# A change to a kernel

A Trainium2 kernel in Tile. Each change is traced through the code before it is run; then its result is given, and at the end why.

## The inputs

From the reference program:

~~~python
D_MODEL = 1024
BATCH = 1
SEQ = 256
DEPTH = 2
GRID_W = 64
CTX_LEN = 256
HEAD_DIM = 64
N_MIXERS = 4
GROUP_W = D_MODEL // N_MIXERS
HEADS = GROUP_W // HEAD_DIM
KV_HEADS_A = HEADS // 2
KV_HEADS_D = HEADS // 2
DIFF_DIM = HEAD_DIM // 2
WINDOW = 128
BLOCK_Q = 128
NA_ROWS = 8
NA_COLS = 16
ROPE_BASE = 10000.0
N_EXPERTS = 16
N_EXPERT_GROUPS = 4
EXPERTS_PER_GROUP = N_EXPERTS // N_EXPERT_GROUPS
TOP_K = 2
D_EXPERT = D_MODEL // 2
MOE_BLOCK = 256
ADA_CHUNKS = 6
EPS = 1e-6
NEG = -1e30
F32 = jnp.float32
COL_SIZES = (HEADS * HEAD_DIM, KV_HEADS_A * HEAD_DIM, KV_HEADS_A * HEAD_DIM,
             HEADS * HEAD_DIM, HEADS * HEAD_DIM, HEADS * HEAD_DIM,
             HEADS * 2 * DIFF_DIM, HEADS * 2 * DIFF_DIM, HEADS * HEAD_DIM,
             HEADS * HEAD_DIM, KV_HEADS_D * HEAD_DIM, KV_HEADS_D * HEAD_DIM)
D_IN = sum(COL_SIZES)
kernel_name = "hybrid_headgroup_diffusion_moe_trunk"
_drawn_inputs = setup_inputs
def setup_inputs(seed: int = 0) -> dict:
    key = jax.random.key(seed)
    ks = jax.random.split(key, 23)
    D = D_MODEL
    def nrm(k, shape, s):
        return jax.random.normal(k, shape, jnp.float32) * s
    def gain(k, shape):
        return 1.0 + 0.02 * jax.random.normal(k, shape, jnp.float32)
    return {
        "x": nrm(ks[0], (BATCH, SEQ, D), 1.0),
        "c": nrm(ks[1], (BATCH, D), 1.0),
        "ctx": nrm(ks[2], (BATCH, CTX_LEN, D), 1.0),
        "c_ctx": nrm(ks[3], (D,), 1.0),
        "ada_w": nrm(ks[4], (DEPTH, D, ADA_CHUNKS * D), 0.25 * D ** -0.5),
        "ada_b": nrm(ks[5], (DEPTH, ADA_CHUNKS * D), 0.02),
        "norm_mix_g": gain(ks[6], (DEPTH, D)),
        "norm_ffn_g": gain(ks[7], (DEPTH, D)),
        "w_in": nrm(ks[8], (DEPTH, D, D_IN), D ** -0.5),
        "qk_g_win": gain(ks[9], (DEPTH, 2, HEAD_DIM)),
        "qk_g_na": gain(ks[10], (DEPTH, 2, HEAD_DIM)),
        "qk_g_diff": gain(ks[11], (DEPTH, 2, DIFF_DIM)),
        "qk_g_gqa": gain(ks[12], (DEPTH, 2, HEAD_DIM)),
        "sink_win": nrm(ks[13], (DEPTH, HEADS), 0.5),
        "rpb_na": nrm(ks[14], (DEPTH, HEADS, 2 * NA_ROWS - 1, 2 * NA_COLS - 1), 0.1),
        "lambda_diff": nrm(ks[15], (DEPTH, 4, DIFF_DIM), 0.1),
        "out_gain": gain(ks[16], (DEPTH, D)),
        "w_out": nrm(ks[17], (DEPTH, D, D), D ** -0.5),
        "router_w": nrm(ks[18], (D, N_EXPERTS), D ** -0.5),
        "router_b": nrm(ks[19], (N_EXPERTS,), 0.01),
        "w_gate": nrm(ks[20], (DEPTH, N_EXPERTS, D, D_EXPERT), D ** -0.5),
        "w_up": nrm(ks[21], (DEPTH, N_EXPERTS, D, D_EXPERT), D ** -0.5),
        "w_down": nrm(ks[22], (DEPTH, N_EXPERTS, D_EXPERT, D), D_EXPERT ** -0.5),
    }
def setup_inputs(seed=0):
    import zlib
    import numpy as np
    out = dict(_drawn_inputs(seed))
    spreads = {}
    factors = {'norm_mix_g': 5.553,
     'norm_ffn_g': 3.436,
     'qk_g_win': 8.0,
     'qk_g_na': 8.0,
     'qk_g_diff': 8.0,
     'qk_g_gqa': 8.0,
     'sink_win': 8.0,
     'rpb_na': 6.792,
     'lambda_diff': 4.655,
     'out_gain': 8.0}
    for name, (base, spread) in spreads.items():
        noise = np.random.default_rng([zlib.crc32(name.encode()), seed]).standard_normal(out[name].shape)
        drawn = base * np.exp(spread * noise) if base else spread * noise
        out[name] = __import__('jax').numpy.asarray(drawn.astype(out[name].dtype))
    for name, factor in factors.items():
        out[name] = (out[name] * factor).astype(out[name].dtype)
    return out
~~~

## The kernel

This version passes the check below. Parts that the changes do not touch are left out, as marked.

~~~python
import math
from contextlib import ExitStack, nullcontext
import numpy as np
import concourse.bass as bass
import concourse.tile as tile
from concourse import mybir
from concourse.ap import dram_disjoint_views
from concourse.masks import make_identity
F32 = mybir.dt.float32
F32R = mybir.dt.float32r
F16 = mybir.dt.float16
BF16 = mybir.dt.bfloat16
I32 = mybir.dt.int32
AF = mybir.ActivationFunctionType
OP = mybir.AluOpType
AX = mybir.AxisListType
D = 1024
L = 2
SEQ = 256
CTX = 256
D_IN = 2560
NE = 16
FF = 512
EPS = 1e-6
NEG = -1e30
CAPS = (96, 64)
NA = 3
NC = (0, 5)
ND = 1
NB = ((4, 5, 7, 3, 6, 8, 2, 1, 0), (1, 3, 4, 0, 5, 2, 6, 7, 8))
PK = dict(c=(0, 16), nmg=(16, 16), og=(32, 16), rw=(48, 128), nfg=(176, 16), ab=(192, 16))
PKN = 208
RW = dict(g=(0, 2 * 448), sink=(896, 8), rb=(904, 16), lam=(920, 256))
RWN = 1176
CN = dict(rope=(0, 2 * 192), bm=(384, 64))
CNN = 448
GROUPS = ("C", "B", "A", "D")
CHUNKS = dict(A=("Aq", "Akv"), B=("Bq", "Bk", "Bv"), C=("Cq", "Ck", "Cv"), D=("Dq", "Dkv"))
ADAN = (0, 3, 5, 5, 4, 4, 5, 5, 4, 5)
CH = dict(Aq=0, Akv=256, Bq=512, Bk=768, Bv=1024, Cq=1280, Ck=1536, Cv=1792, Dq=2048, Dkv=2304)
YC = dict(A=0, B=2, C=4, D=6)
def body(tc, a, dbg=None):
    nc = tc.nc
    ctx = ExitStack()
    V, S, G, PE = nc.vector, nc.scalar, nc.gpsimd, nc.tensor
    def pool(name, bufs=1, space=None, stack=None, side=None):
        kw = {} if space is None else dict(space=space)
        if side is not None:
            kw["side"] = side
        return (stack or ctx).enter_context(tc.tile_pool(name=name, bufs=bufs, reuse_waits="tile", **kw))
# ... lines 51 to 53 left out
    ring_a = pool("ring")
    t4k = pool("t4k")
    ps = pool("ps", space=bass.MemoryType.PSUM)
    def psum(tag):
        return ps.tile([128, 512], F32, name=tag, bufs=dict(mm=2, ada=1, tr=2, S=2, o=1)[tag])
    def prefer(l, *by):
        return tc.high_priority(by[l])
    rots = dict()
    def psum_x(tag, l, n):
        if l == 0:
            return psum(tag)
        rots[tag] = rots.get(tag, 0) + 1
        return psum("ada" if rots[tag] % n == 0 else tag)
# ... lines 67 to 73 left out
    def add_ring(pl, tag, order):
        rings[tag] = pl
        for i in range(len(order)):
            pl.tile([128, 2048], F32, name=f"w{tag}{i}", bufs=1)
        slots_free.extend((tag, i) for i in order)
        pump()
    def add_tile(tag, t):
        fixed[tag, 0] = t
        slots_free.append((tag, 0))
        pump()
    def slot(x):
        return fixed[x] if x in fixed else rings[x[0]].tile([128, 2048], F32, name=f"w{x[0]}{x[1]}", bufs=1)
    def drop_ring(tag):
        assert all(x[0] != tag for x in used)
        slots_free[:] = [x for x in slots_free if x[0] != tag]
    def stream(out, in_):
        with tc.issue_after(state["dma"]) if state["dma"] is not None else nullcontext():
            state["dma"] = nc.sync.dma_start(out, in_).ins
# ... lines 92 to 104 left out
    def next_w(nm):
        if not issued:
            pump()
        n, tag, t = issued.pop(0)
        assert n == nm, (n, nm)
        used.append(tag)
        return t
    def done_w(n=1):
        for _ in range(n):
            slots_free.append(used.pop(0))
        pump()
    ada_q = []
    def jobs_ada(n):
        for _ in range(n):
            l, cg, k = ada_q.pop(0)
            jobs.append((f"ada{l}{cg}", 2048, a["ada_w"][l, 128 * k:128 * k + 128, 2048 * cg:2048 * cg + 2048]))
# ... lines 121 to 126 left out
    def job_in(l, nm):
        jobs.append((f"in{l}{nm}", 256, a["w_in"][l, :, CH[nm]:CH[nm] + 256]))
# ... lines 129 to 151 left out
    pk = const.tile([128, PKN], F32, name="pk")
    nc.scalar.dma_start(pk, a["pk"])
    tab = const.tile([128, 2048], F32, name="tab")
    rw, cn, tri = tab[:, 0:RWN], tab[:, RWN:RWN + CNN], tab[:, RWN + CNN:RWN + CNN + 256]
    def pkv(nm):
        o, n = PK[nm]
        return pk[:, o:o + n]
    def rwv(nm):
        o, n = RW[nm]
        return rw[:, o:o + n]
    scr2 = const.tile([128, 2, 8, 32], F32, name="sc")
    sc, rwp = scr2[:, 0], scr2[:, 1]
    V.memset(sc, 0.0)
    e1 = small.tile([128, 16], F32, name="c_e", bufs=1)
# ... lines 166 to 169 left out
    X = {}
    def load_X(p, src, ts, dma):
        xx = p.tile([128, len(ts), D], F32, name=f"x{ts[0]}")
        for i, t in enumerate(ts):
            X[t] = xx[:, i]
            dma(X[t], src[128 * t:128 * t + 128])
        return xx
    ident = const.tile([128, 128], F32, name="ident")
    make_identity(nc, ident)
    identr = const.tile([128, 128], F32R, name="identr")
    V.tensor_copy(identr, ident)
    sel4 = const.tile([128, 16], F32, name="sel4")
# ... lines 182 to 184 left out
    iot = const.tile([128, 128], F32, name="iot")
    G.iota(iot, pattern=[[1, 128]], base=0, channel_multiplier=0, allow_small_or_imprecise_dtypes=True)
    iot1 = const.tile([128, 128], F32, name="iot1")
    G.iota(iot1, pattern=[[1, 128]], base=1, channel_multiplier=0, allow_small_or_imprecise_dtypes=True)
    pcol = const.tile([128, 1], F32, name="pcol")
    G.iota(pcol, pattern=[[1, 1]], base=0, channel_multiplier=1, allow_small_or_imprecise_dtypes=True)
    mhalf = const.tile([128, 32], F32, name="mhalf")
    V.memset(mhalf, -0.5)
    def late_consts():
        C = {}
        C["upper"] = const.tile([128, 128], BF16, name="upper")
        V.tensor_scalar(C["upper"], iot, pcol, None, op0=OP.is_gt)
        C["ones_b"] = const.tile([128, 128], BF16, name="ones_b")
        V.memset(C["ones_b"], 1.0)
        C["ind2"] = const.tile([128, 2], F32, name="ind2")
# ... lines 200 to 202 left out
        C["sel"] = const.tile([128, 4, 128], F32, name="selm")
# ... lines 204 to 211 left out
        half = C["half"] = const.tile([128, 2], F32, name="half")
# ... lines 213 to 215 left out
        for nm, n, b in (("rep64", 64, 0), ("rep32", 32, 64)):
            C[nm] = const.tile([128, 128], F16, name=nm)
# ... lines 218 to 220 left out
        C["offs"] = const.tile([128, 2], F32, name="offs")
        V.memset(C["offs"][:, 0:1], 1024.0)
        V.memset(C["offs"][:, 1:2], 2048.0)
        C["tid"] = const.tile([128, 4, 2], F32, name="tid")
# ... lines 225 to 227 left out
        C["tok"] = const.tile([128, 2], F32, name="tok")
        for t in range(2):
            V.tensor_scalar(C["tok"][:, t:t + 1], pcol, 128.0 * t, None, op0=OP.add)
        C["tie"] = const.tile([128, 4, 4], F32, name="tie")
# ... lines 232 to 238 left out
    def rsqrt(out, x, d, c=1.0):
        V.tensor_scalar(x, x, 1.0 / (d * c * c), EPS / (c * c), op0=OP.mult, op1=OP.add)
        state["pow"] = G.tensor_tensor(out, x, mhalf[:x.shape[0], :x.shape[1]], op=OP.pow).ins
    modT = [const.tile([128, 2, 32], F32, name=f"modT{l}") for l in range(L)]
    amd = dram.tile([32, 512], F32, name="amd")
    acur = {}
    def ada_step(scr):
        l, cg, k = ada_run.pop(0)
        if k == 0:
            acur["p"] = psum("ada")
            ab = acur["b"] = scr.tile([128, 512], F32, name="abr")
# ... lines 250 to 272 left out
    def ada_block(j, scr):
# ... lines 274 to 281 left out
        ab = scr.tile([128, 512], F32, name="abk", bufs=2)
# ... lines 283 to 290 left out
    def mod_row(l, s, which):
        return ((l * 2 + (which - 2) // 2) * 2 + s) * 4 + 2 * (which % 2)
    def bcast(dst, l, s, which, dma=nc.scalar.dma_start):
        r0 = mod_row(l, s, which)
        dma(dst.rearrange("p (r n) -> p r n", r=2), amd[r0:r0 + 2].unsqueeze(0).to_broadcast([128, 2, 512]))
    T = {}
    lamt = const.tile([128, 4], F32, name="lamt")
    GA = dict(Aq=(0, 64), Ak=(64, 64), Dq=(128, 64), Dk=(192, 64), Cq=(256, 32), Ck=(288, 32), Bq=(320, 64), Bk=(384, 64))
    def gv(l, nm):
        o, n = GA[nm]
        return rw[:, 448 * l + o:448 * l + o + n]
# ... lines 302 to 316 left out
    def lambdas(l):
        lam_init = 0.8 - 0.6 * math.exp(-0.3 * l)
        lp = rwv("lam")[:, 128 * l:128 * l + 128].rearrange("p (a b n) -> p a b n", a=2, b=2)
        t = small.tile([128, 2, 32], F32, name="lm", bufs=1)
        V.tensor_mul(t, lp[:, :, 0], lp[:, :, 1])
        V.tensor_reduce(lamt[:, 0:2], t, axis=AX.X, op=OP.add)
        S.activation(lamt[:, 0:2], lamt[:, 0:2], AF.Exp)
        V.tensor_sub(lamt[:, 2:3], lamt[:, 0:1], lamt[:, 1:2])
        V.tensor_scalar(lamt[:, 3:4], lamt[:, 2:3], lam_init, -1.0, op0=OP.add, op1=OP.mult)
        return lam_init
    def stat(t, scr):
        ss = small.tile([128, 2], F32, name="ss")
        junk = scr.tile([128, 512], F32, name="z", bufs=2).bitcast(BF16)
        S.activation(junk, X[t], AF.Square, accum_out=ss[:, 0:1])
        rsqrt(ss[:, 1:2], ss[:, 0:1], D)
        return ss[:, 1:2]
    def make_hT(l, hTh, hTl, scr, ready):
        gs = small.tile([128, 2, 8], F32, name="gs", bufs=1)
        for s in range(2):
            xns = []
            for t in (2 * s, 2 * s + 1):
                ready(t)
                r = stat(t, scr)
                xn = scr.tile([128, D], F32, name="xn", bufs=4)
# ... lines 341 to 345 left out
            for kp in range(4):
                pt = psum("tr").rearrange("p (k t n) -> p k t n", k=2, t=2)
                f = scr.tile([128, 2, 256], F32, name="hfull", bufs=2)
# ... lines 349 to 359 left out
    SC = 0.125
    cnt = dict(ev=0, lo=0)
    def evac(out, in_, every=3):
        cnt["ev"] += 1
        if cnt["ev"] % every == 0:
            V.tensor_copy(out, in_)
        else:
            S.activation(out, in_, AF.Copy)
    def split_w(nm, pl, tag, bufs):
        w = next_w(nm)
        wp = []
        for q in range(4):
            x = pl.tile([128, 2, 2, 256], F32R, name=tag, bufs=bufs)
            r = w[:, 2 * q:2 * q + 2]
            S.activation(x[:, 0], r, AF.Copy)
            cnt["lo"] += 1
            (G if cnt["lo"] % 4 == 0 else V).tensor_sub(x[:, 1], r, x[:, 0].bitcast(F32))
            wp.append(x)
        done_w()
        return wp
    def products(acc, hT, wp, t, ks, first=True, last=True):
        hh, hl = hT
        c = slice(128 * t, 128 * t + 128)
        for k in ks:
            for i, (lh, rh) in enumerate(((hh, 0), (hl, 0), (hh, 1))):
                PE.matmul(acc, lhsT=lh[:, k, c], rhs=wp[k // 2][:, rh, k % 2], start=first and k == 0 and i == 0,
                          stop=last and k == 7 and i == 2)
    def begin(hT, scr, ws):
        hTh, hTl = hT
        gs = small.tile([128, 2, 8], F32, name="gs", bufs=1)
        xns = []
        def norm(t):
            r = stat(t, scr)
            xn = scr.tile([128, D], F32, name="xn", bufs=4)
            V.tensor_scalar(xn, X[t], r, None, op0=OP.mult)
            xns.append(xn)
# ... lines 396 to 399 left out
        for kp in range(4):
# ... lines 401 to 407 left out
            for s in range(2):
                pt = psum("tr").rearrange("p (k t n) -> p k t n", k=2, t=2)
                f = scr.tile([128, 2, 256], F32, name="hfull", bufs=2)
# ... lines 411 to 426 left out
    class Mixer:
        def __init__(self, l, need_ctx, lam_init):
            self.l, self.need_ctx, self.lam_init = l, need_ctx, lam_init
            self.Vt, self.q, self.k, self.yT = {}, {}, {}, {}
            self.nq = 512 if need_ctx else 256
            self.pending = []
# ... lines 433 to 451 left out
        def flush(self):
            while self.pending:
                self.pending.pop(0)()
        def heads(self, nm, g, nh, d, rope, isq, v=None):
            l, stg = self.l, self.stg
            tiles = list(range(4)) if (not isq or self.need_ctx) else [0, 1]
            W = nh * d
# ... lines 459 to 462 left out
            dst = [self.st.tile([128, 4, nq], F32R, name=tag, bufs=self.nst[tag]) for _ in range(units // 4)]
            def done(t, acc):
                u = stg.tile([128, 256], F32, name="u", bufs=6 if self.need_ctx else 4)[:, :W]
                S.activation(u, acc[:, :W], AF.Copy)
                sq = stg.tile([128, 256], F32, name="sq", bufs=2)[:, :W]
                S.activation(sq, acc[:, :W], AF.Square)
                ss = small.tile([128, 16], F32, name="hss", bufs=4)
# ... lines 470 to 474 left out
                with prefer(self.l, -150, -100):
                    u3 = u.rearrange("p (h d) -> p h d", d=d)
                    if rope and t < 2:
                        t2 = stg.tile([128, 256], F32, name="sq", bufs=2)[:, :W]
# ... lines 479 to 490 left out
                def later():
                    with prefer(self.l, -100, 0):
                        nb = units // 4
                        hb = nh // nb
                        for b in range(nb):
                            uh = u3[:, hb * b:hb * b + hb]
                            sk = stg.tile([128, 4, 128], F32R, name="sk", bufs=3)
# ... lines 498 to 520 left out
        def chunks(self, key):
# ... lines 522 to 525 left out
            v = self.st.tile([128, 4, 256], F32, name="v", bufs=2)
# ... lines 527 to 533 left out
        def scores(self, key, unit_q, units_k, t, k0):
            s = psum("S")
            n = len(units_k)
            for i, uk in enumerate(units_k):
                PE.matmul(s[:, k0:512], lhsT=self.q[key][unit_q // 4][:, unit_q % 4, 128 * t:128 * t + 128],
                          rhs=self.k[key][uk // 4][:, uk % 4, k0:512], start=i == 0, stop=i == n - 1)
            return s
        def put_PT(self, p, k0, PT, cols):
            n = (512 - k0) // 128
            pt = psum("tr").rearrange("p (q n) -> p q n", n=128)
            for i in range(n):
                PE.transpose(pt[:, i], p[:, k0 + 128 * i:k0 + 128 * i + 128], ident)
            evac(PT[:, 0:n, cols:cols + 128], pt[:, :n])
        def soft(self, s, t, k0, key, h, z, scale=-1.0):
            nm = small.tile([128, 4], F32, name="nm")
# ... lines 549 to 552 left out
            if key == "B" and lat:
                bb = self.sm.tile([128, 256], F32, name="bb", bufs=3 if self.need_ctx else 2)
# ... lines 555 to 568 left out
            p = self.sm.tile([128, 512], F32, name="p", bufs=4)
# ... lines 570 to 574 left out
        def attend(self, key, st):
# ... lines 576 to 581 left out
            Z = small.tile([128, 8], F32, name="Z", bufs=2)
            sq = self.sm.tile([128, 512], F32, name="sqo", bufs=1)
            oT = self.sm.tile([128, 512], F32, name="oT", bufs=1)
            for j in range(2):
                PTs = [self.sm.tile([128, 4, 256], F32, name="PT", bufs=self.nPT) for _ in range(2)]
                for tt in range(2):
                    for c in range(2):
# ... lines 589 to 595 left out
                        else:
                            cs = -(32 ** -0.5)
                            p = self.soft(self.scores(key, 2 * h, [2 * h], t, k0), t, k0, key, h, z, cs)
                            lr = small.tile([128, 2], F32, name="lr")
# ... lines 600 to 617 left out
            zr = small.tile([128, 8], F32, name="zr", bufs=2)
            V.reciprocal(zr, Z)
            n2 = small.tile([128, 8], F32, name="n2", bufs=2)
# ... lines 621 to 623 left out
            r = small.tile([128, 8], F32, name="go", bufs=2)
# ... lines 625 to 634 left out
            fs = small.tile([8, 128], F32, name="fs", bufs=2)
# ... lines 636 to 640 left out
            if key not in self.yT:
                n = 0 if self.need_ctx else GROUPS.index(key) % 2
                if n == 0:
                    self.yt = t4k.tile([128, 2, 2, 256], F32, name="t4k", bufs=4)
# ... lines 645 to 650 left out
        def out_pass(self, keys, w, ts, gate, scr, eng):
            for t in ts:
                for h in range(2):
# ... lines 654 to 658 left out
                    z = scr.tile([128, 512], F32, name="z", bufs=2)
# ... lines 660 to 663 left out
    h2d = [dram.tile([512 - 256 * l, D], F32, name=f"h2d{l}") for l in range(L)]
    yd = [dram.tile([1024 - 512 * l, D], F32, name=f"yd{l}") for l in range(L)]
    x1d = dram.tile([256, D], F32, name="x1d")
    EQ = (nc.sync, nc.sync)
    class Moe:
        def __init__(self, l, tiles, pers, scr):
            self.l, self.tiles, self.scr = l, tiles, scr
            nt = self.nt = len(tiles)
            CAP = self.CAP = CAPS[l]
            self.posm = pers.tile([128, nt, NE], F32, name="posm")
            self.mx = pers.tile([128, 2], F32, name="mx")
            self.mxi = pers.tile([1, 1], I32, name="mxi")
            self.persistent(pers)
            self.score = scr.tile([128, nt, 16], F32, name="score")
            ns = nt // 2
            self.gs = pers.tile([128, ns, 8], F32, name="gs")
            self.rwm, self.cb = [], scr.tile([128, ns, 16], F32, name="cb")
            for s in range(ns):
                V.scalar_tensor_tensor(self.gs[:, s], modT[l][:, s, 24:32], 1.0, pkv("nfg")[:, 8 * l:8 * l + 8],
                                       op0=OP.add, op1=OP.mult)
                rwm = scr.tile([128, 8, 32], F32, name=f"rwm{s}")
# ... lines 685 to 690 left out
                cc = scr.tile([16, 128], F32, name="cc")
# ... lines 692 to 695 left out
        def persistent(self, pers):
            nt, CAP = self.nt, self.CAP
            self.wts = pers.tile([128, nt, 2], F32, name="wts")
            self.idx_g = pers.tile([CAP, NE], I32, name="idxg")
            self.idx64 = pers.tile([128, NE], I32, name="idx64")
            self.idx32 = pers.tile([128, NE], I32, name="idx32") if CAP > 64 else None
            self.idv = pers.tile([128, nt, NE, 2], F16, name="idv")
            self.isl = pers.tile([128, 2, 2, NE], F32, name="isl")
# ... lines 704 to 706 left out
            nfg = scr.tile([128, D], F32, name="h2", bufs=3)
            nc.scalar.dma_start(nfg, bass.AP(tensor=a["norm_ffn_g"].tensor, offset=a["norm_ffn_g"].offset + l * D,
                                             ap=[[0, 128], [1, D]]))
            for s in range(2):
                gb = self.gb[s] = scr.tile([128, D], F32, name=f"gb{s}")
                sb = self.sb[s] = scr.tile([128, D], F32, name=f"sb{s}")
# ... lines 713 to 715 left out
        def keep(self, i, t, r):
            h2 = self.scr.tile([128, D], F32, name="h2", bufs=3)
            nc.scalar.activation(h2, X[t], AF.Copy, scale=r)
            G.tensor_tensor(h2, h2, self.gb[t // 2], op=OP.mult)
            G.tensor_tensor(h2, h2, self.sb[t // 2], op=OP.add)
            nc.sync.dma_start(h2d[self.l][128 * i:128 * i + 128], h2)
        def token_tile(self, t):
# ... lines 723 to 725 left out
            xT = scr.tile([128, 8, 128], F32, name="h2T", bufs=1)
# ... lines 727 to 736 left out
            lg = scr.tile([128, 128], F32, name="lg", bufs=2)
# ... lines 738 to 743 left out
        def route(self):
# ... lines 745 to 750 left out
            sel = scr.tile([128, nt, 16], F32, name="sel")
            V.tensor_add(sel, score, rwv("rb").unsqueeze(1).to_broadcast([128, nt, 16]))
            def rank(src, g, nm):
                d = scr.tile([128, 512], F32, name="z", bufs=2)[:, :nt * g * 16].rearrange("p (n i j) -> p n i j", i=4, j=4)
                V.tensor_sub(d, src.unsqueeze(2).to_broadcast([128, nt * g, 4, 4]),
                             src.unsqueeze(3).to_broadcast([128, nt * g, 4, 4]))
                V.tensor_tensor(d, d, C["tie"].unsqueeze(1).to_broadcast([128, nt * g, 4, 4]), op=OP.is_gt)
                rk = scr.tile([128, nt * g, 4], F32, name="r" + nm)
                V.tensor_reduce(rk, d, axis=AX.X, op=OP.add)
                return rk
# ... lines 761 to 763 left out
            gsc = scr.tile([128, nt * 4], F32, name="gsc")
# ... lines 765 to 768 left out
            Mb = scr.tile([128, nt, 16], BF16, name="Mb")
            M = scr.tile([128, nt, 16], F32, name="M")
            oh = scr.tile([128, 2, nt, 16], F32, name="oh")
# ... lines 772 to 787 left out
        def tables(self, oh, M, pp):
# ... lines 789 to 793 left out
            wv = scr.tile([128, 2, nt, 16], F32, name="wv")
            w2 = scr.tile([128, 2, nt], F32, name="w2")
            wsum = scr.tile([128, nt], F32, name="wsum")
            def rest():
                V.tensor_mul(wv, oh, score.unsqueeze(1).to_broadcast([128, 2, nt, 16]))
                V.tensor_reduce(w2, wv, axis=AX.X, op=OP.add)
                V.tensor_add(wsum, w2[:, 0], w2[:, 1])
                V.reciprocal(wsum, wsum)
                V.tensor_mul(self.wts.rearrange("p t k -> p k t"), w2, wsum.unsqueeze(1).to_broadcast([128, 2, nt]))
                V.tensor_reduce(self.mx[:, 0:1], pp[:, n16:n16 + 16], axis=AX.X, op=OP.max)
                V.tensor_copy(self.mxi, self.mx[0:1, 0:1])
            self.rest = rest
        def slot_batch(self, e0, n):
# ... lines 807 to 813 left out
            dd = scr.tile([128, 8], F16, name="dd", bufs=2)
# ... lines 815 to 824 left out
        def start(self):
            self.slot_batch(0, 2)
            self.gsl = []
            for i in range(2):
                gt = t4k.tile([128, D], F32, name="t4k", bufs=4)
                G.memset(gt, 0.0)
                self.gsl.append(gt)
                self.gather(gt[:self.CAP], self.idx_g[:, i:i + 1])
        def slots(self, n, pos_ap, idv_ap, p_i, scr):
            nt = self.nt
            for i in range(nt):
                o_ = scr.tile([128, 128], F16, name="ohs", bufs=4)
                V.tensor_scalar(o_[:, :n], iot1[:, :n], pos_ap(i), None, op0=OP.is_equal)
                PE.matmul(p_i, lhsT=o_[:, :n], rhs=idv_ap(i), start=i == 0, stop=i == nt - 1)
        def gather(self, gt, ix):
            G.indirect_dma_start(out=gt, out_offset=None, in_=h2d[self.l][:, :],
                                 in_offset=bass.IndirectOffsetOnAxis(ap=ix, axis=0),
                                 bounds_check=128 * self.nt - 1, oob_is_err=False)
        def scatter(self, ix, y, parts, view=None):
            yo, n = (yd[self.l] if view is None else self.ydv[view]), 256 * self.nt
            if view is not None and view >= 2 * NE - 2:
                yo, n = yo[:768], 768
            state["sc"] = G.indirect_dma_start(out=yo.rearrange("r (h n) -> (r h) n", h=parts),
                                 out_offset=bass.IndirectOffsetOnAxis(ap=ix, axis=0),
                                 in_=y, in_offset=None, bounds_check=n * parts - 1, oob_is_err=False).ins
        def to_xT(self, gt, n):
            xT = self.p2.tile([128, 8, 128], F32, name="xT", bufs=2)[:, :, :n]
            for hk in range(2):
                pt = psum("tr").rearrange("p (q n) -> p q n", n=128)
                for k in range(4):
                    PE.transpose(pt[:, k, :n], gt[:n, 512 * hk + 128 * k:512 * hk + 128 * k + 128], ident[:n, :n])
                evac(xT[:, 4 * hk:4 * hk + 4], pt[:, :, :n], every=2)
            return xT
        def tokens(self, e):
            xT = self.to_xT(self.gsl[e % 2], self.CAP)
            if e == 0:
                self.slot_batch(2, 2)
            if e + 2 < NE:
                self.gather(self.gsl[e % 2][:self.CAP], self.idx_g[:, e + 2:e + 3])
            return xT
        def first(self, e, between=None):
            l, CAP = self.l, self.CAP
            xT = self.xt.pop(e)
            pa = psum("mm")
            pb = psum(("ada", "o")[e % 2]) if CAP > 64 else None
            for hk in range(2):
                w = [next_w(f"e{l}"), next_w(f"e{l}")]
                for k in range(4):
                    for c in range(2):
                        PE.matmul(pa[64 * c:64 * c + 64], lhsT=xT[:, 4 * hk + k, 0:64], rhs=w[c][:, k],
                                  start=hk == 0 and k == 0, stop=hk == 1 and k == 3)
                if CAP > 64:
                    for k in range(4):
                        for c in range(4):
                            PE.matmul(pb[32 * c:32 * c + 32, 0:256], lhsT=xT[:, 4 * hk + k, 64:96],
                                      rhs=w[c // 2][:, k, 256 * (c % 2):256 * (c % 2) + 256],
                                      start=hk == 0 and k == 0, stop=hk == 1 and k == 3)
                done_w(2)
                if hk == 0 and between is not None:
                    between()
            return pa, pb
        def tk(self):
            t = t4k.tile([128, D], F32, name="t4k", bufs=4)
            self.sg2 = t[64:128, 0:256]
            return t[0:64, 0:512], t[0:64, 512:1024]
        def wide(self):
            t = t4k.tile([128, D], F32, name="t4k", bufs=4)
            return t[:, 0:512], t[:, 512:1024]
        def hidden(self, pa, pb):
            p2 = self.p2
            sg, h = self.tk()
            S.activation(sg, pa[0:64], AF.Silu)
            V.tensor_mul(h, sg, pa[64:128])
            pt = psum("tr").rearrange("p (q n) -> p q n", n=64)
            n = 4
            for k in range(4):
                PE.transpose(pt[:, k], h[:, 128 * k:128 * k + 128], ident[0:64, 0:64])
            if pb is not None:
                h2 = p2.tile([64, 256], F32, name="hh2", bufs=2)
                S.activation(self.sg2, pb[0:64, 0:256], AF.Silu)
                V.tensor_mul(h2, self.sg2, pb[64:128, 0:256])
                for k in range(2):
                    PE.transpose(pt[:, 4 + k], h2[:, 128 * k:128 * k + 128], ident[0:64, 0:64])
                n = 6
            hT = p2.tile([128, 8 if self.CAP > 64 else 4, 64], F32, name="hT", bufs=2 if self.CAP > 64 else 1)
            S.activation(hT[:, :n], pt[:, :n], AF.Copy)
            self.hT = hT
# ... lines 912 to 931 left out
        def gates(self, e):
            g = self.p2.tile([128, 768], F32, name="gsel", bufs=2)
            for i, h in ((0, slice(0, 512)), (1, slice(512, 768)))[:2 if self.CAP > 64 else 1]:
                S.activation(g[:, h], self.g5[1][:, h], AF.Copy, scale=self.isl[:, i, 1, e:e + 1])
                V.scalar_tensor_tensor(g[:, h], self.g5[0][:, h], self.isl[:, i, 0, e:e + 1], g[:, h],
                                       op0=OP.mult, op1=OP.add)
            return g
        def store(self, e, py, py2):
            p2 = self.p2
            g = self.gates(e)
            y = p2.tile([128, 512], F32, name="y", bufs=2)
            V.tensor_mul(y, py, g[:, 0:512])
            self.scatter(self.idx64[:, e:e + 1], y, 2, 2 * e)
            if py2 is not None:
                y2 = p2.tile([128, 256], F32, name="y2", bufs=2)
                state["y"] = V.tensor_mul(y2, py2[:, 0:256], g[:, 512:768]).ins
                self.scatter(self.idx32[:, e:e + 1], y2, 4, 2 * e + 1)
        def experts(self, p2):
            self.p2, self.xt = p2, {}
            self.start()
            self.fetch(0)
            p = self.first(0, lambda: self.fetch(1))
            for e in range(NE):
                if e % 4 == 0 and e + 4 < NE:
                    self.slot_batch(e + 4, 4)
                q = self.next(e, p)
                self.second(e)
                if e == NE - 1:
                    self.early = {t: t4k.tile([128, D], F32, name="t4k", bufs=4) for t in range(2)}
                    for t in range(2):
                        with tc.issue_after(state["sc"]):
                            EQ[t].dma_start(self.early[t], self.rows(t, 0))
                p = q
        def fetch(self, e):
            if e < NE:
                self.xt[e] = self.tokens(e)
        def next(self, e, p):
            def between():
                self.hidden(*p)
                self.fetch(e + 2)
            if e + 1 < NE:
                return self.first(e + 1, between)
            self.hidden(*p)
        def overflow(self):
            l, nt, CAP, p2 = self.l, self.nt, self.CAP, self.p2
            state["dma"] = None
            v = nc.values_load(self.mxi[:1, :1], min_val=0, max_val=512)
            with tc.If(v > CAP):
                ecol = p2.tile([128, 1], F32, name="ecol")
                V.memset(ecol, 0.0)
                with tc.For_i(0, NE, 1) as ei:
                    eq = p2.tile([128, 16], F32, name="eq")
                    V.tensor_scalar(eq, iot[:, 0:16], ecol, None, op0=OP.is_equal)
                    V.tensor_scalar(ecol, ecol, 1.0, None, op0=OP.add)
                    pe_ = p2.tile([128, nt, 16], F32, name="pe_")
                    eqb = eq.unsqueeze(1).to_broadcast([128, nt, 16])
                    V.tensor_mul(pe_, self.posm, eqb)
                    pos = p2.tile([128, nt], F32, name="pos")
                    V.tensor_reduce(pos, pe_, axis=AX.X, op=OP.add)
                    idc = p2.tile([128, nt, 2], F16, name="idc")
                    for k in range(2):
                        V.tensor_mul(pe_, self.idv[:, :, :, k], eqb)
                        idf = p2.tile([128, nt], F32, name="idf")
                        V.tensor_reduce(idf, pe_, axis=AX.X, op=OP.add)
                        V.tensor_copy(idc[:, :, k], idf)
                    for b in range(-(-(128 * nt - CAP) // 128)):
                        posb = p2.tile([128, nt], F32, name="posb")
                        V.tensor_scalar(posb, pos, -float(CAP + 128 * b), None, op0=OP.add)
                        pi = psum("o")
                        self.slots(128, lambda i: posb[:, i:i + 1], lambda i: idc[:, i], pi[:, 0:2], p2)
                        ix = p2.tile([128, 2], I32, name="ix")
                        V.tensor_add(ix, pi[:, 0:2], C["offs"])
                        self.gather(self.gsl[0], ix[:, 0:1])
                        y = self.general(ei, self.to_xT(self.gsl[0], 128))
                        for c in range(2):
                            h = slice(512 * c, 512 * c + 512)
                            z = p2.tile([128, 512], F32, name="y", bufs=2)
                            for s, op in enumerate((OP.is_ge, OP.is_lt)):
                                ms = p2.tile([128, 1], F32, name="ms")
                                V.tensor_scalar(ms, ix[:, 1:2], 512.0, None, op0=op)
                                g = p2.tile([128, 512], F32, name="wk", bufs=2)
                                r = mod_row(l, s, 5) + c
                                nc.sync.dma_start(g, amd[r:r + 1].to_broadcast([128, 512]))
                                if s:
                                    V.scalar_tensor_tensor(z, g, ms, z, op0=OP.mult, op1=OP.add)
                                else:
                                    V.tensor_scalar(z, g, ms, None, op0=OP.mult)
                            V.tensor_mul(y[:, h], y[:, h], z)
                        self.scatter(ix[:, 1:2], y, 1)
        def general(self, ei, xT):
            l, p2 = self.l, self.p2
            pgs = []
            for nm in ("w_gate", "w_up"):
                pg = psum("mm")
                for k in range(8):
                    wk = p2.tile([128, 1, 512], F32, name="wk", bufs=2)
                    nc.sync.dma_start(wk, a[nm][l, bass.ds(ei, 1), 128 * k:128 * k + 128].rearrange("e p n -> p e n"))
                    PE.matmul(pg, lhsT=xT[:, k], rhs=wk[:, 0], start=k == 0, stop=k == 7)
                pgs.append(pg)
            sg, h = self.wide()
            S.activation(sg, pgs[0], AF.Silu)
            V.tensor_mul(h, sg, pgs[1])
            pt = psum("tr").rearrange("p (q n) -> p q n", n=128)
            for k in range(4):
                PE.transpose(pt[:, k], h[:, 128 * k:128 * k + 128], ident)
            hT = p2.tile([128, 4, 128], F32, name="hT", bufs=2)
            S.activation(hT, pt, AF.Copy)
            y = p2.tile([128, D], F32, name="yo")
            for hf in range(2):
                py = psum("S")
                for f in range(4):
                    wk = p2.tile([128, 1, 512], F32, name="wk", bufs=2)
                    nc.sync.dma_start(wk, a["w_down"][l, bass.ds(ei, 1), 128 * f:128 * f + 128,
                                                      512 * hf:512 * hf + 512].rearrange("e p n -> p e n"))
                    PE.matmul(py, lhsT=hT[:, f], rhs=wk[:, 0], start=f == 0, stop=f == 3)
                V.tensor_copy(y[:, 512 * hf:512 * hf + 512], py)
            return y
        def rows(self, t, k):
            r = 512 * (1 - t // 2) + 256 * (1 - k) + 128 * (t % 2)
            return yd[self.l][r:r + 128]
        def combine(self, t, scr):
# ... lines 1053 to 1055 left out
            for k in range(2):
                if k not in yy:
                    yy[k] = scr.tile([128, D], F32, name="yy", bufs=6)
# ... lines 1059 to 1064 left out
    class MoeOnChip(Moe):
        def persistent(self, pers):
            self.tw = pers.tile([128, self.nt, NE, 2], F32, name="tw")
            self.ms = pers.tile([128, self.nt, NE], F32, name="ms")
            self.cnt = pers.tile([128, NE], F32, name="cnt")
            self.wsum = pers.tile([128, self.nt], F32, name="wsum")
            self.h2s = {}
        def keep(self, i, t, r):
            hi, lo = self.h2s[i] = [t4k.tile([128, D], F32R, name="t4k", bufs=4) for _ in range(2)]
            S.activation(hi, X[t], AF.Copy, scale=r)
            if i == 0:
                V.scalar_tensor_tensor(lo, X[t], r, hi.bitcast(F32), op0=OP.mult, op1=OP.subtract)
                return
            for c in range(2):
                h = slice(512 * c, 512 * c + 512)
                z = self.scr.tile([128, 512], F32, name="zn", bufs=2)
                G.tensor_scalar(z, X[t][:, h], r, None, op0=OP.mult)
                G.tensor_sub(lo[:, h], z, hi[:, h].bitcast(F32))
        def modulated(self, xT, px, d):
            sc, sh = self.gs[:, 0, d:d + 1], modT[self.l][:, 0, 16 + d:17 + d]
            if d % 2:
                V.tensor_scalar(xT, px, sc, sh, op0=OP.mult, op1=OP.add)
            else:
                S.activation(xT, px, AF.Identity, bias=sh, scale=sc)
# ... lines 1089 to 1096 left out
            def rest():
                V.tensor_reduce(wsum, ms, axis=AX.X, op=OP.add)
                V.reciprocal(wsum, wsum)
                V.tensor_mul(tw[:, :, :, 1], ms, wsum.unsqueeze(2).to_broadcast([128, nt, 16]))
                V.tensor_reduce(self.mx[:, 0:1], self.cnt, axis=AX.X, op=OP.max)
                V.tensor_copy(self.mxi, self.mx[0:1, 0:1])
            self.rest = rest
        def batch(self, e0):
            p2, nt, n = self.p2, self.nt, 4
            OH = []
            for t in range(nt):
                o = p2.tile([128, n, 2, 64], F32R, name=f"OH{t}")
# ... lines 1109 to 1112 left out
            xT = p2.tile([128, 8, 64 * n], F32, name="xTb")
# ... lines 1114 to 1126 left out
        def weights(self, e0):
            p2, nt, n, OH = self.p2, self.nt, 4, self.OH
            pw = psum("S")
            for e in range(n):
                for t in range(nt):
                    PE.matmul(pw[:, 8 * e:8 * e + 2], lhsT=OH[t][:, e].rearrange("p c x -> p (c x)").bitcast(F32),
                              rhs=self.tw[:, t, e0 + e], start=t == 0, stop=t == nt - 1)
            sw = p2.tile([128, n, 3], F32, name="sw", bufs=2)
            V.tensor_copy(sw[:, :, 0:2], pw[:, 0:8 * n].rearrange("p (e x) -> p e x", x=8)[:, :, 0:2])
            V.tensor_scalar(sw[:, :, 2:3], sw[:, :, 0:1], -128.0, None, op0=OP.add)
            for e in range(n):
                self.sw[e0 + e] = sw[:, e]
        def fetch(self, e):
            pass
        def tk(self):
            return self.sgh[64:128], self.sgh[0:64]
        def wide(self):
            t = self.p2.tile([128, D], F32, name="sgh")
            return t[:, 0:512], t[:, 512:1024]
        def store(self, e, py, py2):
            p2, nt = self.p2, self.nt
            sw = self.sw[e]
            oT = p2.tile([128, nt, 128], F32R, name="oTb")
# ... lines 1150 to 1152 left out
            ys = p2.tile([128, 2, 512], F32R, name="ys")
# ... lines 1154 to 1158 left out
            def add():
                for t in range(nt):
                    for c in range(2):
                        PE.matmul(self.acc[t, c], lhsT=oT[:, t], rhs=ys[:, c], start=False, stop=e == NE - 1)
            self.todo.append(add)
        def experts(self, p2):
            self.p2, self.xt = p2, {}
            self.sw, self.todo = {}, []
            self.sgh, self.y = scr2.rearrange("p a k n -> p (a k n)"), C["sel"].rearrange("p a n -> p (a n)")
            self.batch(0)
            p = self.first(0)
            tags = ["ada", "o", "S", "tr"]
            self.acc = {(t, c): psum(tags[2 * t + c]) for t in range(2) for c in range(2)}
            with tc.issue_after(self.last):
                for (t, c), acc in self.acc.items():
                    PE.matmul(acc, lhsT=ident, rhs=X[t][:, 512 * c:512 * c + 512], start=True, stop=False)
            self.rest()
            self.weights(0)
            add_tile("x", xx.rearrange("p t n -> p (t n)"))
            for e in range(NE):
                q = self.next(e, p)
                if e % 4 == 2 and e + 2 < NE:
                    self.batch(e + 2)
                while self.todo and q:
                    self.todo.pop(0)()
                self.second(e)
                if e % 4 == 2 and e + 2 < NE:
                    self.weights(e + 2)
                p = q
            while self.todo:
                self.todo.pop(0)()
        def finish(self, p2):
            self.p2 = p2
            x = slot([y for y in slots_free if y[0] == "a"][0])
            for t in range(self.nt):
                X[t] = x[:, D * t:D * t + D]
                for c in range(2):
# ... lines 1196 to 1198 left out
                    else:
                        S.activation(X[t][:, h], self.acc[t, c], AF.Copy)
            self.overflow()
            for t in range(self.nt):
                (nc.sync, nc.scalar)[t].dma_start(a["out"][128 * t:128 * t + 128], X[t])
        def overflow(self):
            nt, CAP, p2 = self.nt, self.CAP, self.p2
            state["dma"] = None
            v = nc.values_load(self.mxi[:1, :1], min_val=0, max_val=512)
            with tc.If(v > CAP):
                ecol = p2.tile([128, 1], F32, name="ecol")
                V.memset(ecol, 0.0)
                with tc.For_i(0, NE, 1) as ei:
                    eq = p2.tile([128, 16], F32, name="eq")
                    V.tensor_scalar(eq, iot[:, 0:16], ecol, None, op0=OP.is_equal)
                    V.tensor_scalar(ecol, ecol, 1.0, None, op0=OP.add)
                    eqb = eq.unsqueeze(1).to_broadcast([128, nt, 16])
                    pe_ = p2.tile([128, nt, 16], F32, name="pe_")
                    pos = p2.tile([128, nt, 2], F32, name="pos")
                    for k, src in enumerate((self.posm, self.tw[:, :, :, 1])):
                        V.tensor_mul(pe_, src, eqb)
                        V.tensor_reduce(pos[:, :, k], pe_, axis=AX.X, op=OP.add)
                    for b in range(-(-(128 * nt - CAP) // 128)):
                        posb = p2.tile([128, nt], F32, name="posb")
                        V.tensor_scalar(posb, pos[:, :, 0], -float(CAP + 128 * b), None, op0=OP.add)
                        OH = []
                        for t in range(nt):
                            o = p2.tile([128, 128], F32, name=f"OH{t}")
                            V.tensor_scalar(o, iot1, posb[:, t:t + 1], None, op0=OP.is_equal)
                            OH.append(o)
                        xT = p2.tile([128, 8, 128], F32, name="xTb")
                        for d in range(8):
                            px = psum("mm")[:, 0:128]
                            for i in range(2 * nt):
                                PE.matmul(px, lhsT=self.h2s[i % nt][i // nt][:, 128 * d:128 * d + 128].bitcast(F32),
                                          rhs=OH[i % nt], start=i == 0, stop=i == 2 * nt - 1)
                            self.modulated(xT[:, d], px, d)
                        y = self.general(ei, xT)
                        for t in range(nt):
                            V.tensor_scalar(OH[t], OH[t], pos[:, t, 1:2], None, op0=OP.mult)
                            pt = psum("mm")[:, 0:128]
                            PE.transpose(pt, OH[t], ident)
                            ot = p2.tile([128, 128], F32, name="oTb", bufs=2)
                            V.tensor_copy(ot, pt)
                            for c in range(2):
                                h = slice(512 * c, 512 * c + 512)
                                pz = psum("mm")
                                PE.matmul(pz, lhsT=ot, rhs=y[:, h], start=True, stop=True)
                                z = p2.tile([128, 512], F32, name="y", bufs=2)
                                g = p2.tile([128, 512], F32, name="y", bufs=2)
                                r = mod_row(self.l, 0, 5) + c
                                nc.sync.dma_start(g, amd[r:r + 1].to_broadcast([128, 512]))
                                V.tensor_mul(z, pz, g)
                                V.tensor_add(X[t][:, h], X[t][:, h], z)
# ... lines 1253 to 1255 left out
    C = {}
    for l in range(L):
        need_ctx = l < L - 1
        tiles = list(range(4)) if need_ctx else [0, 1]
        P, Q = sides[l], sides[1 - l]
        stP, stQ = ExitStack(), ExitStack()
        T["ropes"] = pool(f"rt{l}", stack=stP, side=P).tile([128, 2, 2, 320], F32, name="ropes")
        ap_ = pool(f"ada{l}", stack=stP, side=P)
        hp = pool(f"hT{l}", stack=stP, side=P)
        hT = [hp.tile([128, 8, 512], F32R, name=f"hT{i}") for i in range(2)]
        ws = pool(f"ws{l}", stack=stP, side=P)
        stg = pool(f"stg{l}", stack=stP, side=P)
        with ExitStack() as st4:
# ... lines 1269 to 1273 left out
            else:
                make_hT(l, *hT, hs, lambda t: moe.combine(t, fin))
        if l == 0:
            C.update(late_consts())
# ... lines 1278 to 1307 left out
        for s in range(len(tiles) // 2):
            gate[s] = scr.tile([128, D], F32, name=f"gate{s}") if need_ctx else t4k.tile([128, D], F32, name="t4k", bufs=4)
            bcast(gate[s], l, s, 2, dma)
        add_ring(ring_c, "c", range(NC[l]))
        moe = (Moe if l < L - 1 else MoeOnChip)(l, tiles, pers, scr)
        for st in range(2 if need_ctx else 1):
            m.attend(g, st)
# ... lines 1315 to 1318 left out
        for _ in m.out_pass(GROUPS[:-1], w, tiles, gate, scr, G):
# ... lines 1320 to 1322 left out
        for t in m.out_pass((g,), w, tiles, gate, scr, V):
            moe.token_tile(t)
        done_w()
        moe.route()
        if l < L - 1:
            moe.rest()
        stR.close()
        if l == L - 1:
            add_tile("t", tab)
        stM = ExitStack()
        p2 = pool(f"moe{l}", stack=stM, side=P)
        if l < L - 1:
            moe.g5 = {}
            for s in range(len(tiles) // 2):
                g = moe.g5[s] = p2.tile([128, 768], F32, name=f"g5{s}")
                r = mod_row(l, s, 5)
                for c in range(4):
                    if c < 2:
                        nc.sync.dma_start(g[64 * c:64 * c + 64, 0:512], amd[r + c:r + c + 1].to_broadcast([64, 512]))
                    nc.sync.dma_start(g[32 * c:32 * c + 32, 512:768],
                                        amd[r + c // 2:r + c // 2 + 1, 256 * (c % 2):256 * (c % 2) + 256].to_broadcast([32, 256]))
        else:
            moe.gate = p2.tile([128, 512], F32, name="gh")
            for c in range(2):
                r = mod_row(l, 0, 5) + c
                nc.scalar.dma_start(moe.gate[64 * c:64 * c + 64], amd[r:r + 1].to_broadcast([64, 512]))
        with ExitStack() as stE:
            moe.experts(pool(f"moee{l}", stack=stE, side=P))
            if l < L - 1:
                moe.overflow()
        drop_ring("c")
        drop_ring("b")
        stB.close()
        if l == L - 1:
            moe.finish(pool("ov", side=Q))
        if l < L - 1:
            fin = pool(f"fin{l}", stack=stM, side=P)
    stM.close()
    stX.close()
    ctx.close()
def _rope_tables():
    p = np.arange(256)
    row, col = (p // 64).astype(np.float32), (p % 64).astype(np.float32)
    def table(h):
        half = h // 2
        inv = (np.float32(10000.0) ** (-np.arange(half, dtype=np.float32) / np.float32(half))).astype(np.float32)
        cs, sn = [], []
        for pos in (row, col):
            ang = (pos[:, None] * inv).astype(np.float32).astype(np.float64)
            c, s = np.cos(ang), np.sin(ang)
            cs += [c, c]
            sn += [-s, s]
        return np.concatenate(cs + sn, axis=1).astype(np.float32)
    t64, t32 = table(32), table(16)
    return np.concatenate([t64, t32], axis=1)
def _constants():
    cn = np.zeros((128, CNN), np.float32)
    r = _rope_tables()
    cn[:, 0:192], cn[:, 192:384] = r[:128], r[128:]
    qc = np.arange(128) % 64
    cs = np.clip(qc - 8, 0, 48)
    kc = np.arange(64)
    ok = (kc[None] >= cs[:, None]) & (kc[None] < cs[:, None] + 16)
    cn[:, 384:448] = np.where(ok, 0.0, 1e30)
    return cn
# ... lines 1388 to 1392 left out
    def put(nm, v):
        pk[:, PK[nm][0]:PK[nm][0] + v.shape[1]] = v
# ... lines 1395 to 1428 left out
def _perm():
    idx = []
    for c in range(8):
        base = (c // 2) * 256
        j = c % 2
        for p in range(128):
            hh, d = p // 64, p % 64
            h = 2 * hh + j if c // 2 in (0, 3) else 2 * j + hh
            idx.append(base + 64 * h + d)
    return np.array(idx)
_NAMES = ["xc", "pk", "rows", "cn", "rpbt", "ada_w", "ada_b", "w_in", "w_out", "norm_ffn_g", "w_gate", "w_up", "w_down"]
def kernel(**inputs):
# ... lines 1441 to 1446 left out
    for name in _NAMES:
        arr = lay[name]
        arrays[f"in_{name}_dram"] = arr
        args[name] = nc.dram_tensor(f"in_{name}_dram", arr.shape, mybir.dt.from_np(arr.dtype), kind="ExternalInput").ap()
    args["out"] = nc.dram_tensor("out_0_dram", (SEQ, D), F32, kind="ExternalOutput").ap()
# ... lines 1452 to 1456 left out
~~~

## The check

Each version is built for the chip and then run in the instruction-level simulator with its race detector on. The run must end, and the outputs must be finite and agree with the reference within bounds. A version can fail by a data race, a semaphore race, a deadlock, NaN or inf, wrong values, a read of memory that it has not written, or a refusal by the build. The simulator fills memory that was never written with NaN and refuses most reads of bytes that still belong to an earlier tile. Tile gives a tile its slot at its first write; tiles of one tag take their slots in the order in which the code first writes them, while other ready work may be reordered; a deadlock over slots is found when the kernel is built. The race detector takes semaphore waits and drains, with what follows from them, as order. Queue order serves between TensorE's matmuls and transposes, except in the row-tile case below; on another engine it does not order a compute instruction's write after an earlier compute instruction's read, whatever the distance. It also counts as data races, when nothing orders them, two engines on one PSUM bank and 32-partition quadrant, reads included; two matmuls from different row tiles of one tiling mode into one bank and quadrant; and two Pool instructions in which different Q7 cores both read or both write the same 16 partitions, the cores being counted from each operand's start partition. A wait on an engine's compute instruction covers its earlier compute instructions. Most reads of SBUF or PSUM bytes last written under another tensor's name are refused, padding included.

## Change 1, to the kernel above

~~~diff
--- before.py
+++ after.py
@@ -888,7 +888,7 @@
             self.sg2 = t[64:128, 0:256]
             return t[0:64, 0:512], t[0:64, 512:1024]
         def wide(self):
-            t = t4k.tile([128, D], F32, name="t4k", bufs=4)
+            t = self.ow
             return t[:, 0:512], t[:, 512:1024]
         def hidden(self, pa, pb):
             p2 = self.p2
@@ -949,6 +949,7 @@
         def experts(self, p2):
             self.p2, self.xt = p2, {}
             self.start()
+            self.overflow()
             self.fetch(0)
             p = self.first(0, lambda: self.fetch(1))
             for e in range(NE):
@@ -975,6 +976,7 @@
         def overflow(self):
             l, nt, CAP, p2 = self.l, self.nt, self.CAP, self.p2
             state["dma"] = None
+            gt, self.ow = (t4k.tile([128, D], F32, name="t4k", bufs=4) for _ in range(2))
             v = nc.values_load(self.mxi[:1, :1], min_val=0, max_val=512)
             with tc.If(v > CAP):
                 ecol = p2.tile([128, 1], F32, name="ecol")
@@ -1001,8 +1003,9 @@
                         self.slots(128, lambda i: posb[:, i:i + 1], lambda i: idc[:, i], pi[:, 0:2], p2)
                         ix = p2.tile([128, 2], I32, name="ix")
                         V.tensor_add(ix, pi[:, 0:2], C["offs"])
-                        self.gather(self.gsl[0], ix[:, 0:1])
-                        y = self.general(ei, self.to_xT(self.gsl[0], 128))
+                        G.memset(gt, 0.0)
+                        self.gather(gt, ix[:, 0:1])
+                        y = self.general(ei, self.to_xT(gt, 128))
                         for c in range(2):
                             h = slice(512 * c, 512 * c + 512)
                             z = p2.tile([128, 512], F32, name="y", bufs=2)
@@ -1348,8 +1351,6 @@
                 nc.scalar.dma_start(moe.gate[64 * c:64 * c + 64], amd[r:r + 1].to_broadcast([64, 512]))
         with ExitStack() as stE:
             moe.experts(pool(f"moee{l}", stack=stE, side=P))
-            if l < L - 1:
-                moe.overflow()
         drop_ring("c")
         drop_ring("b")
         stB.close()
~~~

### Trace

1. The diff, hunk by hunk.
- `Moe.wide`: no longer allocates a `t4k` tile; returns the halves of `self.ow`.
- `Moe.experts`: calls `self.overflow()` right after `self.start()`, before `self.fetch(0)`.
- `Moe.overflow`: allocates `gt` and `self.ow`, [128, 1024] F32, tag `t4k`, `bufs=4`, outside the `If`.
- Inside the loop: adds `G.memset(gt, 0.0)`; the gather and `to_xT` use `gt` instead of `self.gsl[0]`.
- Main body: the call after `experts` is removed. Only layer 0 is affected, since `MoeOnChip` overrides `wide`, `experts` and `overflow`.

2. Are the inputs of `overflow` written before it now runs? `mxi` comes from `moe.rest()`, called after `route()` and before `experts`. `posm` and `idv` are persistent tiles with no printed writer. `tables`, `slot_batch`, `second` and `combine` are partly left out, and their contents are not guessed. `slot_batch(0, 2)` produces the indices for the first gathers before this point, and `overflow` rebuilds slots for all 16 experts from `posm` and `idv`. `h2d` is stored by `keep` in `token_tile`, earlier. `self.p2` is set on the first line of `experts`. No printed line moves a producer behind the new position.

3. Do four `t4k` slots suffice? `start` writes `gsl[0]` and `gsl[1]`; both stay live until the last gathers and `to_xT`. `gt` and `ow` make four live tiles during the `If`. Older holders are `self.yt`: in layer 0 `n = 0` gives one per group, and their readers are in `out_pass`, before `route`. `keep` of `Moe` uses `scr`, and the layer-0 `gate` tiles come from `scr`. So two slots can be freed before the block. Count: 2 + 2 = 4, exactly the limit. Before the change, the block held `gsl[0]` and the `wide` tile.

4. Does the expert loop regain its slots? The last readers of `gt` and `ow` are inside the `If`. Afterwards `tk` rotates through the two slots beside `gsl`, as before, and `self.early` takes two at e = 15, when `gsl` has had its last read (`fetch(15)` runs in `next(13)`). No cycle: nothing in the block waits for expert work.

5. Tags shared with the expert loop in `p2`. `xT` is [128, 8, 128], bufs 2; `hT` is [128, 4, 128] against [128, 8, 64], both 2 KiB with bufs 2 because 96 > 64; `y` has bufs 2. No tile of these tags exists yet when the block starts, because `fetch(0)` follows it. The same tags in the same pool mean the same space. PSUM: `o`, `mm`, `tr`, `S` are used in the block. `pa` and `pb` are not yet allocated. The `pp` read in `rest` precedes; the PSUM tile of `slot_batch(0, 2)` feeds the indices used by `start`'s gathers.

6. Reads of `gt`. Each trip b = 0..3 (ceil((512 − 96)/128) = 4) does memset, gather, then transposes of all 128 rows. Empty slots get index 0 + 1024, above `bounds_check` 511, and are skipped; the memset leaves zeros there. Memset to gather, and the previous transposes to the next memset, are tracked tile dependencies. Across `ei` trips the default back edge is a barrier. `ow` is written by `Silu` into columns 0:512 and `tensor_mul` into 512:1024 before the transposes read it, all 128 partitions.

7. `state["dma"] = None` now falls mid-stream. The next `stream` loses one `issue_after` edge, which orders issue only; data waits on ring slots remain. The weight DMAs already issued need no instruction of the block, and the block's `wk` loads depend on none of them.

8. Scatters to `yd`. The overflow scatter writes `yd[l]` whole; the expert scatters write through `self.ydv[view]`, defined in left-out lines. Could the two be unordered now? The overflow scatters lie in a loop whose back edge drains and barriers, inside a block scheduled as a unit. The expert scatters come later and also wait on data. The last overflow scatter's completion relative to later views is the thinnest point. The rows differ anyway: positions above 96 against positions up to 96. The `early` reads of `rows(t, 0)` = 768 + 128t now follow the overflow writes instead of preceding them; previously a token overflowed there would have been read too soon, so the order improves.

9. Is the branch taken? 512 tokens × 2 / 16 = 64 per expert on average against 96; layer 0 may stay below. If skipped, `gt` and `ow` are never written at run time and never read.

10. Forecast. No printed line gives a certain fault. The possible ones, ranked: a slot deadlock on `t4k` at an exact count of four, then a `yd` race. The riskiest new access is the read of `gt` after a partial gather, closed by `G.memset(gt, 0.0)`. The version should pass.

Verdict before the run: it passes the check (chance of passing: 66 in 100).

### Result

The version passed the check.

## Why change 1 passed

A near version deadlocked:

~~~text
DeadlockException: Deadlock detected!
Tile wb5_5421 (needed by I-5422, InstDMACopy from kernel.py::91) is waiting for a slot of tag 'wb5' (without tag= or offset=, a tile's tag is its name) of pool 'ringb0' (bufs=1); all of that tag's slots are held by wb5_4265.
Tile t4k_4755 (needed by I-4707, BassTileConditionalBlock from kernel.py::980) is waiting for a slot of tag 't4k' (without tag= or offset=, a tile's tag is its name) of pool 't4k' (bufs=4); only 2 of that tag's slots are held (by t4k_4683, t4k_4688), but this control-flow block can't start until as many are free as its body uses.
[cut]
~~~

From that version to this one:

~~~diff
--- before.py
+++ after.py
@@ -889,5 +889,5 @@
             return t[0:64, 0:512], t[0:64, 512:1024]
         def wide(self):
-            t = t4k.tile([128, D], F32, name="t4k", bufs=4)
+            t = self.ow
             return t[:, 0:512], t[:, 512:1024]
         def hidden(self, pa, pb):
@@ -977,4 +977,5 @@
             l, nt, CAP, p2 = self.l, self.nt, self.CAP, self.p2
             state["dma"] = None
+            gt, self.ow = (t4k.tile([128, D], F32, name="t4k", bufs=4) for _ in range(2))
             v = nc.values_load(self.mxi[:1, :1], min_val=0, max_val=512)
             with tc.If(v > CAP):
@@ -1003,5 +1004,4 @@
                         ix = p2.tile([128, 2], I32, name="ix")
                         V.tensor_add(ix, pi[:, 0:2], C["offs"])
-                        gt = t4k.tile([128, D], F32, name="t4k", bufs=4)
                         G.memset(gt, 0.0)
                         self.gather(gt, ix[:, 0:1])
~~~

The tightest place is tag `t4k`, `bufs=4`. With `self.overflow()` moved behind `self.start()`, both `self.gsl` tiles stay live across the `tc.If`, because `tokens` reads and refills them later. Two slots remain.

The deciding rule comes from the message: a control-flow block "can't start until as many are free as its body uses". In the near version `gt` was allocated inside the `for b` loop and `wide` allocated its own tile on each call of `general`. That loop is a Python `range` of ceil((512 − 96)/128) = 4 trips, so the body made 8 `t4k` tiles, and by the message it uses more slots than the two that were free. The message does not give that number or say how it is counted. The message shows t4k_4755 waiting while only t4k_4683 and t4k_4688 hold slots, likely the two `gsl` tiles. Their release needs the expert loop, which is traced after the block. The `wb5` wait is likely a consequence.

The line `gt, self.ow = (t4k.tile([128, D], F32, name="t4k", bufs=4) for _ in range(2))`, with `t = self.ow` in `wide`, fixes the demand at two: 2 + 2 = 4. The original kernel also allocated in `wide`, 4 tiles in its block, while `gsl[0]`, which that block refilled and read, held a slot. It built all the same, so the demand is not simply the number of tiles that the body makes.

On a chip. No chip run of this version is shown, and a pass in the simulator leaves that open.

The trace in hindsight. Step 3 decided it: 2 + 2 = 4 slots, though it never stated the block's all-at-start demand. One statement in step 3 is loose: "the block held `gsl[0]` and the `wide` tile"; `wide` ran once per b trip, giving 4 tiles, one after another in the code. Steps 2 and 8 rested on left-out lines (`tables`, `slot_batch`, `ydv`), step 5 on the unseen PSUM use of `slot_batch`. Step 8's claim that the `early` reads improve and step 9's guess on the branch are unconfirmed. The result settles the slot deadlock, which the build would find. It does not show whether the branch ran, so the `gt` reads and the `yd` order inside it may be not run.

To carry over. When a `tc.If` block moves to a point where tiles of a shared tag are still live, count the tiles of that tag its body uses across unrolled Python loops, as an upper bound on the slots it uses. The slots it needs must be free at entry, or already held by tiles that its body uses, beside those held by tiles that are read after the block.
